# A change to a kernel

A Trainium2 kernel in Tile. Each change is traced through the code before it is run; then its result is given, and at the end why.

## The inputs

From the reference program:

~~~python
D_MODEL = 1024
BATCH = 1
SEQ = 256
DEPTH = 2
HEAD_DIM = 64
N_HEADS_A = 8
N_HEADS_B = 8
D_A = N_HEADS_A * HEAD_DIM
D_B = N_HEADS_B * HEAD_DIM
D_MIX = D_A + D_B
D_IN = 4 * D_A + 4 * D_B
SPLIT_POINTS = (D_A, 2 * D_A, 3 * D_A, 4 * D_A,
                4 * D_A + D_B, 4 * D_A + 2 * D_B, 4 * D_A + 3 * D_B)
DILATED_PATTERNS = ((128, 1), (512, 4), (2048, 16))
MOBA_BLOCK = 256
MOBA_TOPK = 3
MOBA_QCHUNK = 128
ROPE_THETA = 500000.0
ROPE_DIM = HEAD_DIM // 4
RMS_EPS = 1e-6
NEG_INF = -1e30
kernel_name = "hymba_dilated_moba_sandwich_adaln"
_drawn_inputs = setup_inputs
def setup_inputs(seed: int = 0) -> dict:
    key = jax.random.key(seed)
    ks = jax.random.split(key, 11)
    x = jax.random.normal(ks[0], (BATCH, SEQ, D_MODEL), jnp.float32)
    c = jax.random.normal(ks[1], (BATCH, D_MODEL), jnp.float32)
    offset = jax.random.randint(ks[2], (BATCH, 1), 0, 4096, dtype=jnp.int32)
    positions = (jnp.arange(SEQ, dtype=jnp.int32)[None, :] + offset).astype(jnp.int32)
    pre_norm_gain = 1.0 + 0.02 * jax.random.normal(ks[3], (DEPTH, D_MODEL), jnp.float32)
    post_norm_gain = 1.0 + 0.02 * jax.random.normal(ks[4], (DEPTH, D_MODEL), jnp.float32)
    w_ada = jax.random.normal(ks[5], (DEPTH, D_MODEL, 3 * D_MODEL), jnp.float32) * D_MODEL ** -0.5
    b_ada = 0.01 * jax.random.normal(ks[6], (DEPTH, 3 * D_MODEL), jnp.float32)
    w_in = jax.random.normal(ks[7], (DEPTH, D_MODEL, D_IN), jnp.float32) * D_MODEL ** -0.5
    w_out = jax.random.normal(ks[8], (DEPTH, D_MIX, D_MODEL), jnp.float32) * D_MIX ** -0.5
    return {"x": x, "c": c, "positions": positions,
            "pre_norm_gain": pre_norm_gain, "post_norm_gain": post_norm_gain,
            "w_ada": w_ada, "b_ada": b_ada, "w_in": w_in, "w_out": w_out}
def setup_inputs(seed=0):
    import zlib
    import numpy as np
    out = dict(_drawn_inputs(seed))
    spreads = {}
    factors = {'pre_norm_gain': 3.119, 'post_norm_gain': 3.813, 'b_ada': 2.939}
    for name, (base, spread) in spreads.items():
        noise = np.random.default_rng([zlib.crc32(name.encode()), seed]).standard_normal(out[name].shape)
        drawn = base * np.exp(spread * noise) if base else spread * noise
        out[name] = __import__('jax').numpy.asarray(drawn.astype(out[name].dtype))
    for name, factor in factors.items():
        out[name] = (out[name] * factor).astype(out[name].dtype)
    return out
~~~

## The kernel

This version passes the check below.

~~~python
import math
from contextlib import ExitStack
import concourse.bass as bass
import concourse.tile as tile
from concourse import mybir
from concourse.masks import make_identity
from concourse._compat import with_exitstack
F32 = mybir.dt.float32
F32R = mybir.dt.float32r
I32 = mybir.dt.int32
AF = mybir.ActivationFunctionType
ALU = mybir.AluOpType
PSUM = bass.MemoryType.PSUM
P = 128
HD = 64
RD = 16
RH = RD // 2
EPS = 1e-6
BIG = 1e30
AT_A, AT_B = ((12, 10), (22, 22))
AO = (28, 27)
AO2 = (0, 2)
GATE_D = (3, 1)
OS, OX, OV = ((1, 1), (3, 3), (4, 5))
NRAW, NHI, NLO = (6, 9, 8)
FOLD = 2048
AHEAD = (-12, 4)
H_AT = (2, 2)
NACT = (3,)
XACT = (0, 1)
ADA0, ADA1, ADA2 = ((2, 1), (6, 1), (23, 2))
GROUPS = ((0, 1), (1, 1), (2, 2), (4, 2), (6, 2))
FIRST_LOADS = 'a0 f01 f00 a1 s00 b2 a2 f10 s01 f11 v00 a3 b3 v01 f20 a4 f21 f30 b4 f31'
FIRST_STEPS = """n0 T0 R0 k3 n1 x0 R1 k1 a0 f00 f01 x1 m0 h00 h01 l00 g00 l01 g01 a1 f02 m1 p00 f03 p01 h10 h11 l10
g02 R2 l11 g03 p02 w00 s00 a2 b2 m2 p03 f10 h20 h21 g10 l20 l21 f11 f12 g11 s02 f13 g12 g13 w01 K1
p10 p11 a3 s01 s03 p12 y00 y01 b3 p13 m3 f20 h30 h31 l30 g20 f21 l31 v00 f22 f23 g21 g22 g23 v01 p20
p21 a4 f30 g30 f31 g31 b4 p22 m4 p23 h40 h41 l41 l40 v02 f32 f33 v03 g32 g33 p30 p31 p32 p33"""
GATE_AT = (21, 27)
INV_FREQ = [1.0, 0.1939227432012558, 0.03760603070259094, 0.007292664609849453,
            0.0014142135623842478, 0.00027424818836152554, 5.3182957344688475e-05,
            1.0313385246263351e-05]
def turn_constants():
    from fractions import Fraction
    pi = Fraction("3.14159265358979323846264338327950288419716939937510582097494459230781640628620899")
    rows = []
    for e in (20, 8, -4):
        u = Fraction(2) ** e
        f = u / (2 * pi)
        f -= f.numerator // f.denominator
        f1 = Fraction((f * 4096).numerator // (f * 4096).denominator, 4096)
        g = f - f1
        f2 = Fraction((g * 2 ** 24).numerator // (g * 2 ** 24).denominator, 2 ** 24)
        f3 = g - f2
        rows.append([float(f1 / u), float(f2 / u), float(f3 / u)])
    return rows
@with_exitstack
def trunk(ctx: ExitStack, tc: tile.TileContext, x, c, positions, pre_gain, post_gain,
          w_ada, b_ada, w_in, w_out, out):
    nc = tc.nc
    B, S, DM = x.shape
    L = w_in.shape[0]
    KT = DM // P
    KH = KT // 2
    NT = S // P
    CW = 512
    HALF = KH * P
    NG = len(GROUPS)
    assert B == 1 and NT == 2 and KT == 8 and w_in.shape[2] == 8 * CW and w_out.shape[1] == DM
    cp = ctx.enter_context(tc.tile_pool(name="const", bufs=1))
    wp = ctx.enter_context(tc.tile_pool(name="weights", bufs=1))
    ap = ctx.enter_context(tc.tile_pool(name="acts", bufs=1))
    ps = ctx.enter_context(tc.tile_pool(name="psum", bufs=1, space=PSUM))
    start = ExitStack()
    start.enter_context(tc.manual_schedule())
    NR = NT + KT + L * KT + 2 * L * KT
    rows = cp.tile([NR, P], F32, name="rows")
    posi = cp.tile([NT, P], I32, name="posi")
    xs = ap.tile([P, NT, DM], F32, name="xs")
    for t in range(NT):
        nc.sync.dma_start(xs[:, t, :], x[0, t * P:(t + 1) * P, :])
    nc.scalar.dma_start(posi, positions.rearrange("o (t p) -> (o t) p", p=P))
    nc.scalar.dma_start(rows[NT:NT + KT, :], c.rearrange("o (k p) -> (o k) p", p=P))
    r0 = NT + KT
    nc.scalar.dma_start(rows[r0:r0 + L * KT, :], pre_gain.rearrange("l (k p) -> (l k) p", p=P))
    for l in range(L):
        r0 = NT + (1 + L + 2 * l) * KT
        nc.scalar.dma_start(rows[r0:r0 + 2 * KT, :], b_ada[l, 0:2 * DM].rearrange("(k p) -> k p", p=P))
    nc.vector.tensor_copy(rows[0:NT, :], posi)
    raw_q = {}
    def piece(key):
        raw_q[key] = wp.tile([P, 2, CW], F32, name="raw", bufs=NRAW)
        return raw_q[key]
    def load_weights(src, key, r0, c0):
        nc.sync.dma_start(piece(key), src[r0:r0 + 2 * P, c0:c0 + CW].rearrange("(k p) n -> p k n", p=P))
    def load_first(key):
        k = key[1]
        nc.sync.dma_start(piece(key).rearrange("p c n -> p (c n)"), w_in[0, k * P:(k + 1) * P, 0:2 * CW])
    def load_group(key):
        _, g, q = key
        k0, n = GROUPS[g]
        r = piece(key).rearrange("p k n -> p (k n)").rearrange("p (k s n) -> p k s n", s=2, n=n * P)
        rows_ = slice(q * 4 // n * P, (q + 1) * 4 // n * P)
        for s in range(2):
            c0 = s * DM + k0 * P
            nc.sync.dma_start(r[:, :, s, :], w_ada[0, rows_, c0:c0 + n * P].rearrange("(k p) n -> p k n", p=P))
    def load_ada(key):
        _, l, i, s = key
        k, c0 = (i, s * DM) if i < KT else (2 * (i - KT) + s, 2 * DM)
        nc.sync.dma_start(piece(key).rearrange("p c n -> p (c n)"), w_ada[l, k * P:(k + 1) * P, c0:c0 + DM])
    CH = [0, 1, 2, 4, 5, 6, 3, 7]
    loads = []
    for l in range(L):
        for ci in range(8):
            for hf in range(2):
                if l > 0 or ci > 1:
                    loads.append(("in", l, ci, hf))
        loads += [("out", l, 0, 0), ("out", l, 1, 0), ("out", l, 0, 1), ("out", l, 1, 1)]
    def load(key):
        if key[0] == "first":
            load_first(key)
        elif key[0] == "group":
            load_group(key)
        elif key[0] == "ada":
            load_ada(key)
        else:
            kind, l, ci, hf, s = key
            src, col = (w_in, CH[ci]) if kind == "in" else (w_out, ci)
            load_weights(src[l], key, hf * HALF + 2 * s * P, col * CW)
    stream = []
    for x in FIRST_LOADS.split():
        i, g, m = x[0], int(x[1]), int(x[2:] or 0)
        if i in "ab":
            n = GROUPS[g][1]
            stream += [("group", g, 2 * (i == "b") + q) for q in range(2)]
        elif i == "f":
            stream.append(("first", 2 * g + m))
        else:
            stream.append(("in", 0, 2 if i == "s" else 5, g, m))
    ADA_AT = {}
    for i in range(KH):
        ADA_AT.setdefault(ADA0[0] + ADA0[1] * i, []).append(("ada", 0, KT + i))
        ADA_AT.setdefault(ADA2[0] + ADA2[1] * i, []).append(("ada", 1, KT + i))
    for i in range(KT):
        ADA_AT.setdefault(ADA1[0] + ADA1[1] * i, []).append(("ada", 1, i))
    order = []
    for j, key in enumerate(loads):
        for k in [key] + ADA_AT.get(j, []):
            order += [k + (s,) for s in range(2)]
    stream += [key for key in order if key not in stream]
    ptr = [0]
    def load_upto(key):
        while key not in stream[:ptr[0]]:
            load(stream[ptr[0]])
            ptr[0] += 1
    hi_q, lo_q = {}, {}
    def split_piece(key, a, b, low=True):
        load_upto(key)
        raw = raw_q[key]
        if a == 0:
            hi_q[key] = wp.tile([P, 2, CW], F32R, name="whi", bufs=NHI)
            lo_q[key] = wp.tile([P, 2, CW], F32R, name="wlo", bufs=NLO)
        nc.scalar.activation(hi_q[key][:, a:b, :], raw[:, a:b, :], AF.Copy)
        if low:
            split_low(key, a, b)
    def split_low(key, a, b):
        raw, hi, lo = raw_q[key], hi_q[key], lo_q[key]
        nc.vector.tensor_sub(lo[:, a:b, :], raw[:, a:b, :], hi[:, a:b, :].bitcast(F32))
    def split_half(key):
        for s in range(2):
            if key + (s,) not in hi_q:
                split_piece(key + (s,), 0, 2)
    ident = cp.tile([P, P], F32, name="ident")
    make_identity(nc, ident)
    ones = cp.tile([P, P], F32, name="ones")
    nc.gpsimd.memset(ones, 1.0)
    nhalf = cp.tile([P, 1], F32, name="nhalf")
    nc.gpsimd.memset(nhalf, -0.5)
    dummy = cp.tile([P, 1], F32, name="dummy")
    nc.scalar.activation(dummy, nhalf, AF.Silu)
    onesr = cp.tile([P, P], F32R, name="onesr")
    nc.scalar.activation(onesr, ones, AF.Copy)
    NS = P + S
    SC = [(0, P), (P, NS)]
    masks = [cp.tile([P, NS], F32, name=n) for n in ("mka", "mkb")]
    def make_masks():
        dist = ap.tile([P, NS], I32, name="z", bufs=4)
        nc.gpsimd.iota(dist[:, 0:P], pattern=[[-1, P]], base=0, channel_multiplier=1)
        nc.gpsimd.iota(dist[:, P:NS], pattern=[[-1, S]], base=P, channel_multiplier=1)
        d = dist
        mka, mkb = masks
        tmi = ap.tile([P, NS], I32, name="z", bufs=4)
        tmf = ap.tile([P, NS], F32, name="z", bufs=4)
        cnt = ap.tile([P, NS], F32, name="z", bufs=4)
        nc.vector.tensor_scalar(cnt, d, 128.0, None, op0=ALU.is_le)
        for m in (3, 15):
            nc.vector.tensor_scalar(tmi, d, m, None, op0=ALU.bitwise_and)
            nc.vector.tensor_scalar(tmf, tmi, 0.0, None, op0=ALU.is_equal)
            nc.vector.tensor_add(cnt, cnt, tmf)
        yield
        nc.vector.tensor_scalar(mkb, d, 0.0, BIG, op0=ALU.is_lt, op1=ALU.mult)
        nc.vector.tensor_scalar(tmf, d, 0.0, None, op0=ALU.is_ge)
        nc.vector.tensor_mul(cnt, cnt, tmf)
        nc.vector.tensor_scalar(mka, cnt, 0.0, BIG, op0=ALU.is_equal, op1=ALU.mult)
        for v in (2, 3):
            nc.vector.tensor_scalar(tmf, cnt, float(v), -math.log(v), op0=ALU.is_equal, op1=ALU.mult)
            nc.vector.tensor_add(mka, mka, tmf)
        yield
    mask = make_masks()
    next(mask)
    cs = cp.tile([P, KT], F32, name="cs")
    csz = cp.tile([P, KT, 32], F32, name="csz")
    nc.gpsimd.memset(csz, 0.0)
    posf = cp.tile([P, NT], F32, name="posf")
    cols = cp.tile([P, NR - KT - NT], F32, name="cols")
    gpre = cols[:, 0:L * KT].rearrange("p (l k) -> p l k", l=L)
    bcol = cols[:, L * KT:].rearrange("p (l s k) -> p l s k", l=L, s=2)
    def small_inputs():
        tr = ps.tile([P, CW], F32, name="t", bufs=2)
        nc.tensor.transpose(tr[:, :NR], rows, ident[:NR, :NR])
        nc.scalar.activation(cs, tr[:, NT:NT + KT], AF.Silu)
        nc.vector.tensor_copy(csz[:, :, 0], cs)
        nc.vector.tensor_copy(posf, tr[:, 0:NT])
        nc.vector.tensor_copy(cols, tr[:, KT + NT:NR])
    cose = cp.tile([P, NT, 2, RH], F32, name="cose")
    sine = cp.tile([P, NT, 2, RH], F32, name="sine")
    def make_rope():
        invf = cp.tile([P, RH], F32, name="invf")
        for i in range(RH):
            nc.gpsimd.memset(invf[:, i:i + 1], INV_FREQ[i])
        tcn = cp.tile([P, 3, 3], F32, name="tcn")
        for j, r in enumerate(turn_constants()):
            for i in range(3):
                nc.gpsimd.memset(tcn[:, i, j:j + 1], r[i])
        NA = NT * RH
        ang = cp.tile([P, 4, NA], F32, name="ang")
        pcs = cp.tile([P, 3, NA], F32, name="pcs")
        nc.vector.tensor_mul(ang[:, 0, :].rearrange("p (t i) -> p t i", t=NT),
                             posf[:, :, None].to_broadcast([P, NT, RH]),
                             invf[:, None, :].to_broadcast([P, NT, RH]))
        for j, e in enumerate((20, 8, -4)):
            mg = 1.5 * 2.0 ** (23 + e)
            nc.vector.tensor_scalar(pcs[:, j, :], ang[:, j, :], mg, mg, op0=ALU.add, op1=ALU.subtract)
            nc.vector.tensor_sub(ang[:, j + 1, :], ang[:, j, :], pcs[:, j, :])
        yield
        RND = 1.5 * 2.0 ** 23
        tp = cp.tile([P, 3, 3, NA], F32, name="tp")
        for i in range(3):
            nc.vector.tensor_mul(tp[:, i], pcs, tcn[:, i, :, None].to_broadcast([P, 3, NA]))
        rr = cp.tile([P, 3, NA], F32, name="rr")
        nc.vector.tensor_scalar(rr, tp[:, 0], RND, RND, op0=ALU.add, op1=ALU.subtract)
        nc.vector.tensor_sub(rr, tp[:, 0], rr)
        nc.vector.tensor_add(tp[:, 1], tp[:, 1], tp[:, 2])
        sm = cp.tile([P, 4, NA], F32, name="sm")
        nc.vector.tensor_add(sm[:, 0, :], rr[:, 0, :], rr[:, 1, :])
        nc.vector.tensor_add(sm[:, 0, :], sm[:, 0, :], rr[:, 2, :])
        nc.vector.tensor_scalar(sm[:, 2, :], sm[:, 0, :], RND, RND, op0=ALU.add, op1=ALU.subtract)
        nc.vector.tensor_sub(sm[:, 0, :], sm[:, 0, :], sm[:, 2, :])
        nc.vector.tensor_add(sm[:, 1, :], tp[:, 1, 0, :], tp[:, 1, 1, :])
        nc.vector.tensor_add(sm[:, 1, :], sm[:, 1, :], tp[:, 1, 2, :])
        nc.vector.scalar_tensor_tensor(sm[:, 1, :], ang[:, 3, :], 1.0 / (2.0 * math.pi), sm[:, 1, :],
                                       op0=ALU.mult, op1=ALU.add)
        nc.vector.tensor_add(sm[:, 0, :], sm[:, 0, :], sm[:, 1, :])
        nc.vector.tensor_scalar_add(sm[:, 1, :], sm[:, 0, :], 0.25)
        nc.vector.tensor_scalar(sm[:, 2:4, :], sm[:, 0:2, :], RND, RND, op0=ALU.add, op1=ALU.subtract)
        nc.vector.tensor_sub(sm[:, 0:2, :], sm[:, 0:2, :], sm[:, 2:4, :])
        yield
        sn = sm[:, 0, :].rearrange("p (t i) -> p t i", t=NT)
        co = sm[:, 1, :].rearrange("p (t i) -> p t i", t=NT)
        nc.scalar.activation(sine[:, :, 0, :], sn, AF.Sin, scale=-2.0 * math.pi)
        nc.scalar.activation(sine[:, :, 1, :], sn, AF.Sin, scale=2.0 * math.pi)
        nc.scalar.activation(cose[:, :, 0, :], co, AF.Sin, scale=2.0 * math.pi)
        nc.scalar.activation(cose[:, :, 1, :], co, AF.Sin, scale=2.0 * math.pi)
        yield
    acc, mod = {}, {}
    folded = set()
    def ada_step(key):
        _, l, i = key
        folded.add((l, i))
        for s in range(2):
            load_upto(key + (s,))
        r = [raw_q[key + (s,)].rearrange("p c n -> p (c n)") for s in range(2)]
        if i < KT:
            if i == 0:
                acc[l, 0] = ap.tile([P, 2 * DM], F32, name="acc_ss")
            for s in range(2):
                fold(acc[l, 0][:, s * DM:(s + 1) * DM], r[s], i, i == 0)
        else:
            if i == KT:
                gg = ap.tile([P, DM], F32, name="acc_g")
                nc.gpsimd.memset(gg, 0.0)
                nc.scalar.dma_start(gg[0:1, :], b_ada[l:l + 1, 2 * DM:])
                acc[l, 1] = gg
            for s in range(2):
                fold(acc[l, 1], r[s], 2 * (i - KT) + s, False)
    def fold(a, r, k, first):
        for i in range(0, a.shape[1], min(FOLD, a.shape[1])):
            sl = slice(i, min(i + FOLD, a.shape[1]))
            if first:
                nc.vector.tensor_scalar_mul(a[:, sl], r[:, sl], cs[:, k:k + 1])
            else:
                nc.vector.scalar_tensor_tensor(a[:, sl], r[:, sl], cs[:, k:k + 1], a[:, sl], op0=ALU.mult, op1=ALU.add)
    def mod_of(l, part, nb=4):
        pm = ps.tile([P, CW], F32, name="t", bufs=2)
        for b in range(nb):
            nc.tensor.transpose(pm[:, b * P:(b + 1) * P], part[:, b * P:(b + 1) * P], ident)
        return pm[:, :nb * P].rearrange("p (b j i) -> p b j i", b=nb, j=4)[:, :, :, 0]
    def mod_done(l, k0, n):
        d = mod[l][:, :, k0:k0 + n]
        nc.vector.tensor_add(d, d, bcol[:, l, :, k0:k0 + n])
        nc.vector.scalar_tensor_tensor(d[:, 1, :], d[:, 1, :], 1.0, gpre[:, l, k0:k0 + n],
                                       op0=ALU.add, op1=ALU.mult)
    def ada_sum(l):
        assert all((l, i) in folded for i in range(KT))
        pm = ps.tile([P, CW], F32, name="o", bufs=1)
        for j in range(4):
            nc.tensor.matmul(pm[32 * j:32 * j + 32, :], ones[:, 0:32], acc[l, 0][:, j * CW:(j + 1) * CW],
                             start=True, stop=True, tile_position=(0, 32 * j))
        part = ap.tile([P, CW], F32, name="hf", bufs=2)
        nc.scalar.activation(part, pm, AF.Copy)
        parts[l] = part
    parts = {}
    def ada_mod(l):
        v = mod_of(l, parts[l])
        mod[l] = ap.tile([P, 2, KT], F32, name="mod", bufs=2)
        d = mod[l].rearrange("p s (h b) -> p b (s h)", h=2)
        nc.vector.tensor_copy(d, v)
        mod_done(l, 0, KT)
    first_pm = {}
    def first_ada(g, h):
        n = GROUPS[g][1]
        w = 2 * n * P
        if h == 0:
            first_pm[g] = ps.tile([P, CW], F32, name="o", bufs=1)
        pm = first_pm[g]
        for q in (0, 1) if n == 1 else (2 * h, 2 * h + 1):
            key = ("group", g, q)
            load_upto(key)
            r = raw_q[key].rearrange("p k n -> p (k n)")
            for i in range(4 // n):
                k = q * 4 // n + i
                j = k % 4
                nc.tensor.matmul(pm[32 * j:32 * j + 32, :w], csz[:, k, :], r[:, i * w:(i + 1) * w],
                                 start=k < 4, stop=k >= 4, tile_position=(0, 32 * j))
        if h == 1 or n == 1:
            part = ap.tile([P, CW], F32, name="hf", bufs=2)
            nc.scalar.activation(part[:, :w], pm[:, :w], AF.Copy)
            return part
    def first_mod(g, part):
        k0, n = GROUPS[g]
        v = mod_of(0, part, 2 * n)
        if g == 0:
            mod[0] = ap.tile([P, 2, KT], F32, name="mod", bufs=2)
        nc.vector.tensor_reduce(mod[0][:, :, k0:k0 + n], v.rearrange("p (s k) j -> p s k j", s=2),
                                axis=mybir.AxisListType.X, op=ALU.add)
        mod_done(0, k0, n)
    gate = {}
    gsplit = {}
    def gate_begin(l):
        assert all((l, KT + i) in folded for i in range(KH))
        pg = ap.tile([P, DM], F32, name="gate")
        src = bass.AP(tensor=post_gain.tensor, offset=post_gain.offset + l * DM, ap=[[0, P], [1, DM]])
        nc.scalar.dma_start(pg, src)
        gate[l] = pg
        ghi = wp.tile([P, 2, CW], F32R, name="whi", bufs=NHI)
        glo = wp.tile([P, 2, CW], F32R, name="wlo", bufs=NLO)
        gg = acc[l, 1].rearrange("p (h n) -> p h n", h=2)
        for h in range(2):
            nc.scalar.activation(ghi[:, h], gg[:, h], AF.Copy)
            nc.vector.tensor_sub(glo[:, h], gg[:, h], ghi[:, h].bitcast(F32))
            gsplit[l, h] = (ghi[:, h], glo[:, h])
    def gate_end(l, h):
        pm = ps.tile([P, CW], F32, name="o", bufs=1)
        ghi, glo = gsplit.pop((l, h))
        nc.tensor.matmul(pm, onesr, ghi, start=True, stop=False)
        nc.tensor.matmul(pm, onesr, glo, start=False, stop=True)
        sl = slice(h * CW, (h + 1) * CW)
        nc.vector.tensor_mul(gate[l][:, sl], pm, gate[l][:, sl])
    def rstd_of(ms, other=None):
        e = ap.tile([P, 2], F32, name="rstd", bufs=4)
        if other is None:
            nc.gpsimd.tensor_scalar(e[:, 0:1], ms, EPS, None, op0=ALU.add)
        else:
            nc.gpsimd.tensor_scalar(e[:, 0:1], ms, other, EPS, op0=ALU.add, op1=ALU.add)
        nc.gpsimd.tensor_tensor(e[:, 1:2], e[:, 0:1], nhalf, op=ALU.pow)
        return e[:, 1:2]
    hT = {}
    def parts_of(l, g):
        if (l, g) not in hT:
            hT[l, g] = tuple(ap.tile([P, KH, NT, P], F32R, name=n, bufs=3) for n in ("hi", "lo"))
        return hT[l, g]
    def pre_norm(l, t):
        xn = ap.tile([P, DM], F32, name="tmp", bufs=1)
        ms = ap.tile([P, 2], F32, name="ms", bufs=4)
        for cc in range(2):
            sl = slice(cc * CW, (cc + 1) * CW)
            nc.scalar.activation(xn[:, sl], xs[:, t, sl], AF.Square, scale=1.0 / 32.0, accum_out=ms[:, cc:cc + 1])
        r = rstd_of(ms[:, 0:1], ms[:, 1:2])
        nc.scalar.activation(xn[:, 0:CW], xs[:, t, 0:CW], AF.Copy, scale=r)
        nc.vector.tensor_scalar_mul(xn[:, CW:DM], xs[:, t, CW:DM], r)
        return xn
    def make_h(l, t, xn, halves=(0, 1)):
        for g in halves:
            pt = ps.tile([P, CW], F32, name="t", bufs=2)
            for j in range(KH):
                k = g * KH + j
                nc.tensor.transpose(pt[:, j * P:(j + 1) * P], xn[:, k * P:(k + 1) * P], ident)
            hf = ap.tile([P, KH, P], F32, name="hf", bufs=2)
            hi, lo = parts_of(l, g)
            for j in range(0, KH, 2):
                for i in (j, j + 1):
                    k = g * KH + i
                    nc.vector.tensor_scalar(hf[:, i, :], pt[:, i * P:(i + 1) * P], mod[l][:, 1, k:k + 1],
                                            mod[l][:, 0, k:k + 1], op0=ALU.mult, op1=ALU.add)
                nc.scalar.activation(hi[:, j:j + 2, t], hf[:, j:j + 2], AF.Copy)
            for j in range(0, KH, 2):
                nc.vector.tensor_sub(lo[:, j:j + 2, t], hf[:, j:j + 2], hi[:, j:j + 2, t].bitcast(F32))
    def product(bank, act, t, key, first, last, part=None):
        if key + (0 if part is None else part,) not in hi_q:
            split_upto(seq.index(key) + 1)
        ahi, alo = act
        for k in range(KH) if part is None else (2 * part, 2 * part + 1):
            whi, wlo = hi_q[key + (k // 2,)], lo_q[key + (k // 2,)]
            for i, (a, w) in enumerate(((ahi, whi), (alo, whi), (ahi, wlo))):
                nc.tensor.matmul(bank, a[:, k, t, :], w[:, k % 2, :], start=first and k + i == 0,
                                 stop=last and k == KH - 1 and i == 2)
    def gate_product(bank, act, u, key, hf):
        if key + (0,) not in hi_q:
            split_upto(seq.index(key) + 1)
        ahi, alo = act
        for b in range(2):
            for k in range(KH):
                whi, wlo = hi_q[key + (k // 2,)], lo_q[key + (k // 2,)]
                c0 = (2 * u + b) * P
                for i, (a, w) in enumerate(((ahi, whi), (alo, whi), (ahi, wlo))):
                    nc.tensor.matmul(bank[:, b * S:(b + 1) * S], w[:, k % 2, c0:c0 + P],
                                     a[:, k].rearrange("p t q -> p (t q)"),
                                     start=hf + b + k + i == 0, stop=hf + b == 2 and k == KH - 1 and i == 2)
    qk, vv, gs, qkT, oo = {}, {}, {}, {}, {}
    mm = {}
    def evac(l, ci, t):
        bank = mm.pop((l, ci, t))
        col = CH[ci]
        br, kind = divmod(col, 4)
        if kind < 2:
            if t == 0 or (br, kind) not in qk:
                qk[br, kind] = ap.tile([P, NT, CW], F32, name="qk", bufs=3)
            d = qk[br, kind][:, t, :]
            nc.scalar.activation(d, bank, AF.Copy, scale=-0.125 if kind == 0 else 1.0)
            if t == 1:
                rotate(qk[br, kind])
        elif kind == 2:
            if t == 0:
                vv[br] = ap.tile([P, NT, CW], F32, name="vv", bufs=1)
            if (l, ci) == (0, 5) and parked:
                nc.vector.tensor_add(vv[br][:, t, :], bank, parked[0][:, t, :])
            else:
                nc.scalar.activation(vv[br][:, t, :], bank, AF.Copy)
        else:
            if t == 0:
                gs[br] = ap.tile([P, NT, CW], F32, name="gs", bufs=1)
            nc.scalar.activation(gs[br][:, t, :], bank, AF.Silu)
            for p in (2 * t, 2 * t + 1):
                silu.add((br, p))
                if br == 1 and (br, p) in heads:
                    finish(br, p)
    def rotate(d):
        h = d.rearrange("p t (h e) -> p t h e", e=HD)
        ra = ap.tile([P, NT, 8, RD], F32, name="ra", bufs=2)
        rb = ap.tile([P, NT, 8, RD], F32, name="rb", bufs=2)
        cosb = cose.rearrange("p t a i -> p t (a i)")[:, :, None, :].to_broadcast([P, NT, 8, RD])
        nc.vector.tensor_mul(ra, h[:, :, :, 0:RD], cosb)
        for a, b in ((0, RH), (RH, 0)):
            nc.vector.tensor_mul(rb[:, :, :, a:a + RH], h[:, :, :, b:b + RH],
                                 sine[:, :, a // RH, None, :].to_broadcast([P, NT, 8, RH]))
        nc.vector.tensor_add(h[:, :, :, 0:RD], ra, rb)
    def st_T(br, p):
        pt = ps.tile([P, CW], F32, name="t", bufs=2)
        for i in range(2):
            for t in range(NT):
                nc.tensor.transpose(pt[:, (2 * i + t) * P:(2 * i + t + 1) * P],
                                    qk[br, i][:, t, p * P:(p + 1) * P], ident)
        d = ap.tile([P, 2 * S], F32, name="qkT", bufs=2)
        nc.scalar.activation(d, pt, AF.Copy)
        qkT[br, p] = d
    pr = {}
    def st_S(br, p):
        d = qkT.pop((br, p))
        bank = [ps.tile([P, CW], F32, name="s", bufs=2) for _ in range(2)]
        rows = [slice(i * HD, (i + 1) * HD) for i in range(2)]
        for t, (a, b) in enumerate(SC):
            for i in range(2):
                nc.tensor.matmul(bank[i][:, a:b], d[rows[i], t * P:(t + 1) * P], d[rows[i], S:S + b - a],
                                 start=True, stop=True)
        den = ap.tile([P, 2, NT, 2], F32, name="den", bufs=4)
        pp = []
        for i in range(2):
            z = ap.tile([P, NS], F32, name="z", bufs=4)
            for t, (a, b) in enumerate(SC):
                nc.vector.tensor_tensor_reduce(z[:, a:b], bank[i][:, a:b], masks[br][:, a:b], 1.0, 3.0e38,
                                               ALU.add, ALU.min, accum_out=den[:, 0, t, i:i + 1])
            for t, (a, b) in enumerate(SC):
                nc.scalar.activation(z[:, a:b], z[:, a:b], AF.Exp, bias=den[:, 0, t, i:i + 1], scale=-1.0,
                                     accum_out=den[:, 1, t, i:i + 1])
            pp.append(z)
        rc = ap.tile([P, NT, 2], F32, name="rc", bufs=2)
        nc.vector.reciprocal(rc, den[:, 1])
        for i in range(2):
            for t, (a, b) in enumerate(SC):
                if 2 * t + i in NACT:
                    nc.scalar.activation(pp[i][:, a:b], pp[i][:, a:b], AF.Copy, scale=rc[:, t, i:i + 1])
                else:
                    nc.vector.tensor_scalar_mul(pp[i][:, a:b], pp[i][:, a:b], rc[:, t, i:i + 1])
        pr[br, p] = pp
    pT = {}
    def st_X(br, p):
        pp = pr.pop((br, p))
        res = []
        for i in range(2):
            pt = ps.tile([P, CW], F32, name="t", bufs=2)
            for b in range(3):
                nc.tensor.transpose(pt[:, b * P:(b + 1) * P], pp[i][:, b * P:(b + 1) * P], ident)
            d = ap.tile([P, NS], F32, name="pT", bufs=3)
            if i in XACT:
                nc.scalar.activation(d, pt[:, :NS], AF.Copy)
            else:
                nc.vector.tensor_copy(d, pt[:, :NS])
            res.append(d)
        pT[br, p] = res
    def st_V(br, p):
        res = pT.pop((br, p))
        ob = ps.tile([P, CW], F32, name="o", bufs=1)
        v = vv[br]
        for n, (c0, q0, t) in enumerate(((0, 0, 0), (P, P, 0), (2 * P, P, 1))):
            for i in range(2):
                h = slice((2 * p + i) * HD, (2 * p + i + 1) * HD)
                nc.tensor.matmul(ob[i * HD:(i + 1) * HD, q0:q0 + P], v[:, t, h], res[i][:, c0:c0 + P],
                                 start=t == 0, stop=n != 1, tile_position=(0, i * HD))
        if p == 0:
            oo[br] = ap.tile([P, KH, S], F32, name="oo", bufs=2)
        heads.add((br, p))
        if br == 1 and (br, p) in silu:
            finish(br, p, ob[:, :S])
        else:
            nc.scalar.activation(oo[br][:, p, :], ob[:, :S], AF.Copy)
    oT = {}
    heads, silu = set(), set()
    def finish(br, p, src=None):
        heads.remove((br, p))
        silu.remove((br, p))
        o = oo[br][:, p, :]
        nc.vector.tensor_mul(o, o if src is None else src, gs[br][:, p // 2, (p % 2) * S:(p % 2 + 1) * S])
        if p == 0:
            oT[br] = tuple(ap.tile([P, KH, NT, P], F32R, name=n, bufs=3) for n in ("hi", "lo"))
            ready_o[br] = 0
        assert ready_o[br] == p
        ready_o[br] += 1
        hi, lo = [a[:, p].rearrange("p t q -> p (t q)") for a in oT[br]]
        nc.scalar.activation(hi, o, AF.Copy)
        nc.vector.tensor_sub(lo, o, hi.bitcast(F32))
    ready_o = {}
    yb = {}
    def out_product(l, t, cc, br):
        if br == 0:
            yb[t, cc] = ps.tile([P, CW], F32, name="mm", bufs=3)
        assert ready_o[br] == KH
        product(yb[t, cc], oT[br], t, ("out", l, cc, br), br == 0, br == 1)
    def post_norm(l, t, last):
        ms = ap.tile([P, 4], F32, name="ms2", bufs=2)
        sq = ap.tile([P, CW], F32, name="sq", bufs=1)
        yg = ap.tile([P, DM], F32, name="tmp", bufs=1)
        for cc in range(2):
            nc.scalar.activation(sq, yb[t, cc], AF.Square, scale=1.0 / 32.0, accum_out=ms[:, cc:cc + 1])
            sl = slice(cc * CW, (cc + 1) * CW)
            nc.vector.tensor_mul(yg[:, sl], yb.pop((t, cc)), gate[l][:, sl])
        r = rstd_of(ms[:, 0:1], ms[:, 1:2])
        for cc in range(2):
            sl = slice(cc * CW, (cc + 1) * CW)
            nc.vector.scalar_tensor_tensor(xs[:, t, sl], yg[:, sl], r, xs[:, t, sl], op0=ALU.mult, op1=ALU.add)
            if last:
                nc.sync.dma_start(out[0, t * P:(t + 1) * P, sl], xs[:, t, sl])
    xT, xn0 = [], []
    def first_norm(t):
        xT.append(ap.tile([P, KT, P], F32, name=("acc_g", "gate")[t]))
        xn = ap.tile([P, DM], F32, name=("tmp", "acc_ss")[t])
        ms = ap.tile([P, 2], F32, name="ms", bufs=4)
        nc.scalar.activation(xn, xs[:, t, :], AF.Square, scale=1.0 / 32.0, accum_out=ms[:, 0:1])
        r = rstd_of(ms[:, 0:1])
        nc.vector.tensor_scalar_mul(xn, xs[:, t, :], r)
        xn0.append(xn)
    def first_x(t):
        for g in range(2):
            pt = ps.tile([P, CW], F32, name=("t", "s")[t], bufs=2)
            for j in range(KH):
                k = g * KH + j
                nc.tensor.transpose(pt[:, j * P:(j + 1) * P], xn0[t][:, k * P:(k + 1) * P], ident)
            nc.scalar.activation(xT[t][:, g * KH:(g + 1) * KH, :].rearrange("p k q -> p (k q)"), pt, AF.Copy)
    hfs = {}
    def first_h(g, t):
        k0, n = GROUPS[g]
        j0 = k0 % KH
        hi = parts_of(0, k0 // KH)[0]
        hf = ap.tile([P, KH, P], F32, name="hf", bufs=2)
        for j in range(n):
            k = k0 + j
            nc.vector.tensor_scalar(hf[:, j, :], xT[t][:, k, :], mod[0][:, 1, k:k + 1], mod[0][:, 0, k:k + 1],
                                    op0=ALU.mult, op1=ALU.add)
        nc.scalar.activation(hi[:, j0:j0 + n, t], hf[:, 0:n, :], AF.Copy)
        hfs[t] = (g, hf)
    def first_lo(g, t):
        k0, n = GROUPS[g]
        j0 = k0 % KH
        hi, lo = hT[0, k0 // KH]
        assert hfs[t][0] == g
        nc.vector.tensor_sub(lo[:, j0:j0 + n, t], hfs[t][1][:, 0:n, :], hi[:, j0:j0 + n, t].bitcast(F32))
        first_done.add((g, t))
    first_done = set()
    def ready(t, k):
        assert all((g, t) in first_done for g, (k0, n) in enumerate(GROUPS) if k0 <= k)
    def first_product(q, j, ci):
        whi, wlo = hi_q["first", 2 * q + j], lo_q["first", 2 * q + j]
        for t in range(NT):
            ready(t, 2 * q + j)
            if q == 0 and j == 0:
                mm[0, ci, t] = (ps.tile([P, CW], F32, name="s", bufs=2) if ci * t else
                                ps.tile([P, CW], F32, name="mm", bufs=3))
            hi, lo = hT[0, q // 2]
            k = 2 * (q % 2) + j
            for i, (a, w) in enumerate(((hi, whi), (lo, whi), (hi, wlo))):
                nc.tensor.matmul(mm[0, ci, t], a[:, k, t, :], w[:, ci, :],
                                 start=q == 0 and j == 0 and i == 0, stop=q == 3 and j == 1 and i == 2)
    parked = []
    def early(t, part):
        if not parked:
            parked.append(ap.tile([P, NT, CW], F32, name="oo", bufs=2))
        ready(t, 2 * part + 1)
        if part == 0:
            mm[0, 5, t] = ps.tile([P, CW], F32, name="t", bufs=2)
        product(mm[0, 5, t], hT[0, 0], t, ("in", 0, 5, 0), True, True, part)
        if part == 1:
            nc.scalar.activation(parked[0][:, t, :], mm.pop((0, 5, t)), AF.Copy)
    def sub_in(l, ci, hf, t, part=None):
        if l == 0 and part is not None:
            ready(t, 4 * hf + 2 * part + 1)
        begin = hf == 0 or (l, ci) == (0, 5) and len(parked) > 0
        if (l, ci, t) not in mm:
            tag = "mm" if (l, ci) != (0, 2) else ("s", "t")[t]
            mm[l, ci, t] = ps.tile([P, CW], F32, name=tag, bufs=3 if tag == "mm" else 2)
        if CH[ci] % 4 == 3:
            gate_product(mm[l, ci, t], hT[l, hf], t, ("in", l, ci, hf), hf)
        else:
            product(mm[l, ci, t], hT[l, hf], t, ("in", l, ci, hf), begin, hf == 1, part)
        if hf == 1 and part != 0:
            evac(l, ci, t)
    seq = list(loads)
    spl = [0]
    def split_upto(n):
        while spl[0] < min(n, len(seq)):
            split_half(seq[spl[0]])
            for a in ADA_AT.get(spl[0], []):
                ada_step(a)
            spl[0] += 1
    def keep_clock(n):
        pt = ps.tile([P, CW], F32, name="s", bufs=2)
        for _ in range(n):
            nc.tensor.matmul(pt.rearrange("p (a b) -> p a b", b=P), onesr,
                             onesr[:, None, :].to_broadcast([P, 4, P]), start=True, stop=True)
    rope = make_rope()
    for step in FIRST_STEPS.split():
        i, g, m = step[0], int(step[1]), int(step[2:] or 0)
        if i == "R":
            next(rope)
        elif i == "T":
            small_inputs()
        elif i == "n":
            first_norm(g)
        elif i == "x":
            first_x(g)
        elif i == "f":
            split_piece(("first", 2 * g + m // 2), m % 2, m % 2 + 1, False)
        elif i == "g":
            split_low(("first", 2 * g + m // 2), m % 2, m % 2 + 1)
        elif i == "k":
            keep_clock(int(step[1:]))
        elif i == "K":
            next(mask)
        elif i in "ab":
            parts[g] = first_ada(g, int(i == "b"))
        elif i == "m":
            first_mod(g, parts[g])
        elif i == "h":
            first_h(g, m)
        elif i == "l":
            first_lo(g, m)
        elif i == "p":
            first_product(g, *divmod(m, 2))
        elif i in "wy":
            split_piece(("in", 0, 2 if i == "w" else 5, g, m), 0, 2)
        elif i == "s":
            sub_in(0, 2, g, m // 2, m % 2)
        elif i == "v":
            early(m // 2, m % 2)
    start.close()
    ctx.enter_context(tc.manual_schedule(engines={mybir.EngineType.PE}))
    for ci in range(2):
        for t in range(NT):
            evac(0, ci, t)
    for l in range(L):
        nxt = l + 1 < L
        slots = []
        if l > 0:
            slots += [(0, 0, 0), (0, 1, 0), (1, 0, 0), (1, 1, 0), (0, 0, 1), (0, 1, 1), (1, 0, 1), (1, 1, 1)]
        for ci in range(2, 8):
            if l > 0 or ci != 2 and not (ci == 5 and parked):
                slots += [(ci, 0, 0), (ci, 0, 1)]
            slots += [(ci, 1, 0), (ci, 1, 1)]
        side = {}
        def at(i, f, *a):
            side.setdefault(i, []).append((f, a))
        for p in range(4):
            for br, o in ((0, AT_A[l]), (1, AT_B[l])):
                d = OS[l], OX[l], OV[l]
                at(o + 2 * p, st_T, br, p)
                at(o + d[0] + 2 * p, st_S, br, p)
                at(o + d[1] + 2 * p, st_X, br, p)
                at(o + d[2] + 2 * p, st_V, br, p)
        for p in range(4):
            at(AO[l] + AO2[l] * p // 2, finish, 0, p)
        at(GATE_AT[l], gate_begin, l)
        for h in range(2):
            at(GATE_AT[l] + GATE_D[l] + h, gate_end, l, h)
        if l > 0:
            for g in range(2):
                at(H_AT[g], make_h, l, 1, xn0[1], (g,))
        for n, (ci, hf, t) in enumerate(slots):
            i = n + 32 - len(slots)
            split_upto(seq.index(("in", l, ci, hf)) + AHEAD[l])
            sub_in(l, ci, hf, t)
            for f, a in side.get(i, []):
                f(*a)
        base = seq.index(("out", l, 0, 0))
        split_upto(base + 2)
        out_product(l, 0, 0, 0)
        for i in range(32, 42):
            for f, a in side.get(i, []):
                f(*a)
        out_product(l, 0, 1, 0)
        split_upto(base + 4)
        if nxt:
            ada_sum(l + 1)
        out_product(l, 0, 0, 1)
        if nxt:
            ada_mod(l + 1)
        out_product(l, 0, 1, 1)
        post_norm(l, 0, not nxt)
        if nxt:
            xn0[0] = pre_norm(l + 1, 0)
        for cc, br in (((0, 0), (1, 0), (0, 1)) if nxt else ((0, 0), (0, 1), (1, 0))):
            out_product(l, 1, cc, br)
        if nxt:
            split_upto(base + 6)
            make_h(l + 1, 0, xn0[0])
        out_product(l, 1, 1, 1)
        post_norm(l, 1, not nxt)
        if nxt:
            xn0[1] = pre_norm(l + 1, 1)
_INS = ["x", "c", "positions", "pre_norm_gain", "post_norm_gain", "w_ada", "b_ada", "w_in", "w_out"]
_OUTS = [((1, 256, 1024), "float32")]
def kernel(**inputs):
    import numpy as _np
    import concourse.bacc as _bacc
    import concourse.tile as _tile
    from concourse import mybir as _mybir
    from concourse.bass_utils import run_bass_kernel_spmd as _run
    nc = _bacc.Bacc("TRN2", target_bir_lowering=False, num_devices=1)
    arrays, args = {}, []
    for name in _INS:
        a = _np.ascontiguousarray(inputs[name])
        arrays[f"in_{name}_dram"] = a
        args.append(nc.dram_tensor(f"in_{name}_dram", a.shape, _mybir.dt.from_np(a.dtype), kind="ExternalInput").ap())
    for i, (shape, dtype) in enumerate(_OUTS):
        dt = _mybir.dt.from_np(_np.dtype(dtype))
        args.append(nc.dram_tensor(f"out_{i}_dram", shape, dt, kind="ExternalOutput").ap())
    with _tile.TileContext(nc) as tc:
        trunk(tc, *args)
    r = _run(nc, [arrays], core_ids=[0])
    got = tuple(r.results[0][f"out_{i}_dram"] for i in range(len(_OUTS)))
    return got[0]
~~~

## The check

Each version is built for the chip and then run in the instruction-level simulator with its race detector on. The run must end, and the outputs must be finite and agree with the reference within bounds. A version can fail by a data race, a semaphore race, a deadlock, NaN or inf, wrong values, a read of memory that it has not written, or a refusal by the build. The simulator fills memory that was never written with NaN and refuses most reads of bytes that still belong to an earlier tile. Tile gives a tile its slot at its first write; tiles of one tag take their slots in the order in which the code first writes them, while other ready work may be reordered; a deadlock over slots is found when the kernel is built.

## Change 1, to the kernel above

~~~diff
--- before.py
+++ after.py
@@ -24,7 +24,7 @@
 OS, OX, OV = ((1, 1), (3, 3), (4, 5))
 NRAW, NHI, NLO = (6, 9, 8)
 FOLD = 2048
-AHEAD = (-12, 4)
+AHEAD = (3, 4)
 H_AT = (2, 2)
 NACT = (3,)
 XACT = (0, 1)
@@ -502,6 +502,9 @@
                 nc.scalar.activation(z[:, a:b], z[:, a:b], AF.Exp, bias=den[:, 0, t, i:i + 1], scale=-1.0,
                                      accum_out=den[:, 1, t, i:i + 1])
             pp.append(z)
+        pr[br, p] = pp, den
+    def st_N(br, p):
+        pp, den = pr[br, p]
         rc = ap.tile([P, NT, 2], F32, name="rc", bufs=2)
         nc.vector.reciprocal(rc, den[:, 1])
         for i in range(2):
@@ -700,7 +703,7 @@
         elif i == "v":
             early(m // 2, m % 2)
     start.close()
-    ctx.enter_context(tc.manual_schedule(engines={mybir.EngineType.PE}))
+    ctx.enter_context(tc.manual_schedule(engines={mybir.EngineType.PE, mybir.EngineType.DVE}))
     for ci in range(2):
         for t in range(NT):
             evac(0, ci, t)
@@ -721,6 +724,7 @@
                 d = OS[l], OX[l], OV[l]
                 at(o + 2 * p, st_T, br, p)
                 at(o + d[0] + 2 * p, st_S, br, p)
+                at(o + d[0] + 1 + 2 * p, st_N, br, p)
                 at(o + d[1] + 2 * p, st_X, br, p)
                 at(o + d[2] + 2 * p, st_V, br, p)
         for p in range(4):
~~~

### Trace

1. Hunks.
 - `AHEAD = (3, 4)`: in layer 0, weight splitting runs to index+3. Touches tags `raw` (6), `whi` (9), `wlo` (8).
 - `st_S` stores `pp, den`. New `st_N` does the reciprocal (tag `rc`, 2) and the scaling of `z` (4), reading `den` (4).
 - `manual_schedule(engines={PE, DVE})`: Vector instructions after `start.close()` now keep code order.
 - `st_N` is placed at `o + d[0] + 1 + 2 * p`.

2. Who writes `pr` before `st_N` and `st_X`? `st_S` leaves the tuple. `st_N` unpacks it without popping, and the retained last line `pr[br, p] = pp` then replaces it by the list. Layer 0 branch 0: T 12, S 13, N 14, X 15, V 16; p=1: S 15, N 16, X 17; p=3: S 19, N 20, X 21. Branch 1: S 23, N 24, X 25, and so on to N 30, X 31. Layer 1 has N at 12 and X at 13 for p=0. N always precedes its X, so `pp = pr.pop((br, p))` receives two tiles.

3. Do the slots for `z` and `den` hold? At slot 15 the side list holds X(0) before S(1), since p=0 was appended first. At most two pairs of `z` exist, of which the older has had its last read. `den` has four slots and lives one step longer. `rc` is allocated and consumed within one `st_N`. This closes at `bufs=4`. The operands of the moved instructions are unchanged SBUF tiles.

4. Does layer 0 fit with AHEAD 3? `loads` has indices 0..11 for ci 2..7 and 12..15 for the out halves. At index i the split reaches i+2, so three halves are live: 6 `wlo` pieces. `gate_begin(0)` adds one `glo`: 7 of 8, and `whi` 7 of 9. The out phase does `split_upto(base + 4)`: four halves, 8 pieces, exactly 8 `wlo`. `split_upto(base + 6)` comes after three of the four t=1 products, so one old half plus two new ones gives 6 pieces. Folding earlier only helps the `folded` asserts. Layer 0 closes.

5. Does layer 1 fit when Vector keeps code order? Layer 1's input halves are indices 16 (ci 0, hf 0), 17, 18, 19, then 20 for ci 2. Slots begin `(0, 0, 0), (0, 1, 0), (1, 0, 0), (1, 1, 0), (0, 0, 1)`.
 - n=0: `split_upto(16 + 4)` splits 16..19: 8 `wlo` pieces, all 8 slots.
 - n=1: `split_upto(17 + 4)` splits half 20. Its first `wlo` tile is written by `nc.vector.tensor_sub(lo[:, a:b, :], ...)` and needs a ninth slot.
 
 Each of halves 16..19 is read again for t=1, at n=4..7. The first release of a `wlo` slot is therefore after `sub_in(1, 0, 0, 1)` at n=4.

6. Can the tensor engine reach n=4 while Vector waits? The n=4 product reads `a[:, k, t, :]` with t=1 from `hT[1, 0]`. Those columns come from `at(H_AT[g], make_h, l, 1, xn0[1], (g,))` with H_AT (2, 2), so they are traced after `sub_in` at n=2. In `make_h` the Vector instructions `nc.vector.tensor_scalar(hf[:, i, :], ...)` and `nc.vector.tensor_sub(lo[:, j:j + 2, t], ...)` write them. Both stand behind the n=1 `tensor_sub` of half 20 in the Vector code order.

7. Is the ring complete? Vector `tensor_sub` for half 20 waits for a `wlo` slot; the slot waits for the n=4 matmuls of half 16; those wait for `hT[1, 0]` at t=1; that waits for Vector's `make_h` instructions, behind the same `tensor_sub`. Could another `wlo` slot be free? Halves 16..19 hold all 8, and each has a t=1 reader at n=4..7. `split_upto` skips nothing here: `spl[0]` is 20 after n=0.

8. Why does this not contradict the passing version, which has `AHEAD[1] = 4` too? There only PE was held to code order. The blocked subtraction could be overtaken by the ready `make_h` instructions on Vector, since they share no tag and no data with it. Adding DVE removes that escape. The ninth `whi` slot lets the Scalar copy of piece (20, 0) proceed, but piece (20, 1) only waits; Scalar is still free to be reordered, so the ring needs no Scalar link.

9. Could a race, uninitialised read or refusal come earlier? The new order adds constraints and moves no read before its writer; `den[:, 1]` is filled by the four Exp accumulations in `st_S`. No new space is taken. The slot ring is found when the kernel is built, before any value can be compared. The forecast is a deadlock over `wlo` slots at the start of layer 1, certain from the printed order.

Verdict before the run: it deadlocks (chance of passing: 4 in 100).

### Result

The version deadlocked.

~~~text
DeadlockException: Deadlock detected!
Tile whi_2005 (needed by I-2007, InstActivation from kernel.py::162) is waiting for a slot of tag 'whi' (without tag= or offset=, a tile's tag is its name) of pool 'weights' (bufs=9); all of that tag's slots are held by whi_1873, whi_1879, whi_1885, whi_1891, whi_1962, whi_1968, whi_1974, whi_1980, whi_1999.
Tile wlo_2000 (needed by I-2002, InstTensorTensor from kernel.py::167) is waiting for a slot of tag 'wlo' (without tag= or offset=, a tile's tag is its name) of pool 'weights' (bufs=8); all of that tag's slots are held by wlo_1874, wlo_1880, wlo_1886, wlo_1892, wlo_1963, wlo_1969, wlo_1975, wlo_1981.
Tile raw_2166 (needed by I-2167, InstDMACopy from kernel.py::94) is waiting for a slot of tag 'raw' (without tag= or offset=, a tile's tag is its name) of pool 'weights' (bufs=6); all of that tag's slots are held by raw_1997, raw_2003, raw_2023, raw_2029, raw_2076, raw_2082.
If the tiles on a line above must be live at the same time, raise bufs= for their tag or give some of them another tag.
  line 787, in kernel: with _tile.TileContext(nc) as tc:
~~~

## Trying a fix

Steps 5 to 8 found it: `wlo_2000` is half 20's first piece, and `wlo_1874` to `wlo_1981` are halves 16 to 19. Repair: split half 20 after `make_h`. Same slip: `finish(1, 0)` awaits `gs`, held until `finish(0, 3)`, which is coded later.

~~~diff
--- before.py
+++ after.py
@@ -20,10 +20,10 @@
 AT_A, AT_B = ((12, 10), (22, 22))
 AO = (28, 27)
-AO2 = (0, 2)
+AO2 = (0, 1)
 GATE_D = (3, 1)
 OS, OX, OV = ((1, 1), (3, 3), (4, 5))
 NRAW, NHI, NLO = (6, 9, 8)
 FOLD = 2048
-AHEAD = (3, 4)
+AHEAD = (3, 2)
 H_AT = (2, 2)
 NACT = (3,)
~~~

Half 20 is now split at n=3, behind `make_h` at n=2, so the n=4 product can free its slots. By n=27 `spl[0]` is 31, enough for the `folded` asserts. Layer 1's `finish(0, p)` calls fall at 27, 27, 28, 28, before `gs[1]` is written at n=30, and after both `silu` entries exist. The remaining risk is another tag with one or two slots whose Vector reader is coded late; none was found in the recount. Chance of passing: 88 in 100.

The patched version passed the check.

The run confirms that the two edits together pass; the patched version was not run on a chip. The patch cures the fault but gives up lookahead: layer 1 splits to index+1, not index+3. `H_AT = (0, 0)` with `AHEAD[1] = 4` is another place, untried. No run showed the `gs` ring or tested `AO2` alone. "after both `silu` entries exist": branch 0 has four, all present by n=27.

## Why change 1 failed

Under `manual_schedule(engines={mybir.EngineType.PE, mybir.EngineType.DVE})` Vector keeps code order, and a slot frees only after its tile's last use, here its last reader. A Vector write that waits for a slot therefore must not stand before Vector work which that last reader needs. Before the change Vector could run `make_h` ahead of the blocked subtraction.

The same rule covers `gs`, which has one slot, by the code and not by a run. In layer 1 `evac` at n=30 has Scalar write `gs[1]` and calls `finish(1, 0)`, which reads it on Vector. With `AO2[1] = 2`, `finish(0, 3)`, the last reader of `gs[0]`, is coded later in n=30, behind that read.

On a chip. The build stops while the instructions are being ordered, so no program exists and nothing reaches a chip.

The trace in hindsight. The forecast reached the real cause. Step 7 holds and decided it, with step 5's count of eight live tiles and step 6's code order.

Step 6 is false where it says that `nc.vector.tensor_scalar(hf[:, i, :], ...)` writes the columns of `hT[1, 0]`. It writes `hf`; `nc.scalar.activation(hi[:, j:j + 2, t], hf[:, j:j + 2], AF.Copy)` then writes the `hi` columns, and only `lo` is written by Vector. Both still depend on Vector's `tensor_scalar`, so the ring stands.

The index+3 of step 1 is the bound that `split_upto` excludes; the last half split is index+2, as step 4 says.

Step 5 is false in "n=0: `split_upto(16 + 4)` splits 16..19". `split_upto(base + 6)`, with base 12, had already split 16 and 17, so n=0 adds only 18 and 19. The live total of 8 is unchanged, and the gap between wlo_1892 and wlo_1963 fits this.

The message bears out step 8 on the ninth `whi` slot: whi_1999 holds it and whi_2005 waits. The trace stopped at the first ring and did not look at `gs`. The failing build stopped there too; the values after the `st_N` move and with `AHEAD[0] = 3` were first checked with the patched version, and they agreed with the reference.

To carry over. When an engine is newly held to code order in a kernel that reuses a fixed number of slots, find each allocation beyond `bufs` and check whether anything that must run to free a slot is written later on that same engine, also where another engine does the waiting write and this one reads its result.
